# Staging of gate prefetch buffers and retention operand slots between the attention projection and the retention projection

A Trainium2 kernel in Tile, reviewed for correctness before it was run.

## The reference

~~~python
import jax
import jax.numpy as jnp
from jax import lax
import numpy as np
D_MODEL = 1024
BATCH = 1
SEQ = 1024
DEPTH = 1
ATT_GROUPS = ((128, 1), (512, 4), (2048, 16))
ATT_HEADS_PER_GROUP = 4
ATT_HEADS = ATT_HEADS_PER_GROUP * len(ATT_GROUPS)
ATT_HEAD_DIM = 128
ATT_BLOCK = 128
ATT_W = ATT_HEADS * ATT_HEAD_DIM
ATT_OUT_W = ATT_HEADS_PER_GROUP * ATT_HEAD_DIM
RET_HEADS = 4
RET_QK_DIM = D_MODEL // RET_HEADS
RET_V_DIM = 2 * D_MODEL // RET_HEADS
RET_QK_W = RET_HEADS * RET_QK_DIM
RET_V_W = RET_HEADS * RET_V_DIM
RET_CHUNK = 128
D_FF = 4 * D_MODEL
IN_SPLITS = (ATT_W, ATT_W, ATT_W, RET_QK_W, RET_QK_W, RET_V_W, RET_V_W, D_MODEL, D_MODEL)
IN_W = sum(IN_SPLITS)
EPS = 1e-6
kernel_name = 'hybrid_dilated_attention_retention_block'
def rmsnorm(x, g):
    xf = x.astype(jnp.float32)
    y = xf * lax.rsqrt(jnp.mean(xf * xf, axis=-1, keepdims=True) + EPS)
    return (y * g.astype(jnp.float32)).astype(x.dtype)
def alibi_slopes(n_heads):
    return jnp.asarray(2.0 ** (-8.0 * np.arange(1, n_heads + 1, dtype=np.float32) / n_heads), dtype=jnp.float32)
def dilated_group(q, k, v, slopes, window, dilation):
    B, S, H, Dh = q.shape
    span = dilation * ATT_BLOCK
    s_pad = -(-S // span) * span
    L = s_pad // dilation
    nb = L // ATT_BLOCK
    reach = window // dilation
    def to_blocks(t):
        t = jnp.pad(t, ((0, 0), (0, s_pad - S), (0, 0), (0, 0)))
        t = t.reshape(B, L, dilation, H, Dh).transpose(0, 2, 3, 1, 4)
        return t.reshape(B, dilation, H, nb, ATT_BLOCK, Dh)
    def with_prev(t):
        prev = jnp.pad(t, ((0, 0), (0, 0), (0, 0), (1, 0), (0, 0), (0, 0)))[:, :, :, :-1]
        return jnp.concatenate([prev, t], axis=4)
    qb = to_blocks(q)
    kb = with_prev(to_blocks(k))
    vb = with_prev(to_blocks(v))
    s = jnp.einsum('brhnqd,brhnkd->brhnqk', qb, kb, preferred_element_type=jnp.float32) * (Dh ** -0.5)
    qi = jnp.arange(ATT_BLOCK)[:, None]
    kj = jnp.arange(2 * ATT_BLOCK)[None, :]
    dist = ATT_BLOCK + qi - kj
    blk = jnp.arange(nb)[:, None, None]
    valid = (dist >= 0) & (dist <= reach) & ((blk - 1) * ATT_BLOCK + kj >= 0)
    bias = -slopes[:, None, None] * (dist * dilation).astype(jnp.float32)
    s = jnp.where(valid[None, None, None], s + bias[None, None, :, None], -jnp.inf)
    m = jnp.max(s, axis=-1)
    p = jnp.exp(s - m[..., None])
    den = jnp.sum(p, axis=-1)
    o = jnp.einsum('brhnqk,brhnkd->brhnqd', p, vb.astype(jnp.float32)) / den[..., None]
    lse = m + jnp.log(den)
    o = o.reshape(B, dilation, H, L, Dh).transpose(0, 3, 1, 2, 4).reshape(B, s_pad, H, Dh)[:, :S]
    lse = lse.reshape(B, dilation, H, L).transpose(0, 3, 1, 2).reshape(B, s_pad, H)[:, :S]
    return o, lse
def retention(q, k, v):
    B, S, H, dk = q.shape
    dv = v.shape[-1]
    C = RET_CHUNK
    N = S // C
    log_g = jnp.log(1.0 - 2.0 ** (-5.0 - jnp.arange(H, dtype=jnp.float32)))
    idx = jnp.arange(C, dtype=jnp.float32)
    diff = idx[:, None] - idx[None, :]
    decay = jnp.where(diff >= 0, jnp.exp(log_g[:, None, None] * jnp.maximum(diff, 0.0)), 0.0)
    xi = jnp.exp(log_g[None, :] * (idx[:, None] + 1.0))
    zeta = jnp.exp(log_g[None, :] * (C - 1.0 - idx[:, None]))
    g_chunk = jnp.exp(log_g * C)
    qc = q.astype(jnp.float32).reshape(B, N, C, H, dk)
    kc = (k.astype(jnp.float32) * (dk ** -0.5)).reshape(B, N, C, H, dk)
    vc = v.astype(jnp.float32).reshape(B, N, C, H, dv)
    s = jnp.einsum('bnqhd,bnkhd->bnhqk', qc, kc) * decay[None, None]
    inner = jnp.einsum('bnhqk,bnkhv->bnqhv', s, vc)
    kz = kc * zeta[None, None, :, :, None]
    def step(state, xs):
        q_i, kz_i, v_i = xs
        cross = jnp.einsum('bqhd,bhdv->bqhv', q_i, state)
        state = state * g_chunk[None, :, None, None] + jnp.einsum('bkhd,bkhv->bhdv', kz_i, v_i)
        return state, cross
    state0 = jnp.zeros((B, H, dk, dv), jnp.float32)
    _, cross = lax.scan(step, state0, (qc.transpose(1, 0, 2, 3, 4), kz.transpose(1, 0, 2, 3, 4), vc.transpose(1, 0, 2, 3, 4)))
    cross = cross.transpose(1, 0, 2, 3, 4) * xi[None, None, :, :, None]
    return (inner + cross).reshape(B, S, H, dv)
def head_groupnorm(o, g, b):
    B, S, H, dv = o.shape
    mu = jnp.mean(o, axis=-1, keepdims=True)
    var = jnp.mean(jnp.square(o - mu), axis=-1, keepdims=True)
    y = ((o - mu) * lax.rsqrt(var + EPS)).reshape(B, S, H * dv)
    return y * g.astype(jnp.float32) + b.astype(jnp.float32)
def setup_inputs(seed: int = 0) -> dict:
    key = jax.random.key(seed)
    ks = jax.random.split(key, 14)
    def nrm(k, shape, scale):
        return scale * jax.random.normal(k, shape, jnp.float32)
    return {
        'x': nrm(ks[0], (BATCH, SEQ, D_MODEL), 1.0),
        'norm1_g': 1.0 + nrm(ks[1], (DEPTH, D_MODEL), 0.02),
        'w_in': nrm(ks[2], (DEPTH, D_MODEL, IN_W), D_MODEL ** -0.5),
        'q_norm_g': 1.0 + nrm(ks[3], (DEPTH, ATT_HEADS, ATT_HEAD_DIM), 0.02),
        'k_norm_g': 1.0 + nrm(ks[4], (DEPTH, ATT_HEADS, ATT_HEAD_DIM), 0.02),
        'ret_gn_g': 1.0 + nrm(ks[5], (DEPTH, RET_V_W), 0.02),
        'ret_gn_b': nrm(ks[6], (DEPTH, RET_V_W), 0.02),
        'w_proj_a': nrm(ks[7], (DEPTH, ATT_OUT_W, D_MODEL), ATT_OUT_W ** -0.5),
        'w_proj_b': nrm(ks[8], (DEPTH, RET_V_W, D_MODEL), RET_V_W ** -0.5),
        'w_out': nrm(ks[9], (DEPTH, D_MODEL, D_MODEL), D_MODEL ** -0.5),
        'norm2_g': 1.0 + nrm(ks[10], (DEPTH, D_MODEL), 0.02),
        'w_up': nrm(ks[11], (DEPTH, D_MODEL, D_FF), D_MODEL ** -0.5),
        'w_down': nrm(ks[12], (DEPTH, D_FF, D_MODEL), D_FF ** -0.5),
    }
def reference(x, norm1_g, w_in, q_norm_g, k_norm_g, ret_gn_g, ret_gn_b, w_proj_a, w_proj_b, w_out, norm2_g, w_up, w_down):
    B, S, _ = x.shape
    slopes = alibi_slopes(ATT_HEADS)
    bounds = np.cumsum((0,) + IN_SPLITS).tolist()
    for l in range(DEPTH):
        xn = rmsnorm(x, norm1_g[l])
        wl = w_in[l]
        qa, ka, va, qr, kr, vr, gr, gate_a, gate_b = [xn @ wl[:, bounds[i]:bounds[i + 1]] for i in range(len(IN_SPLITS))]
        qa = rmsnorm(qa.reshape(B, S, ATT_HEADS, ATT_HEAD_DIM), q_norm_g[l])
        ka = rmsnorm(ka.reshape(B, S, ATT_HEADS, ATT_HEAD_DIM), k_norm_g[l])
        va = va.reshape(B, S, ATT_HEADS, ATT_HEAD_DIM)
        outs, lses = [], []
        for gi, (window, dilation) in enumerate(ATT_GROUPS):
            hs = slice(gi * ATT_HEADS_PER_GROUP, (gi + 1) * ATT_HEADS_PER_GROUP)
            o, lse = dilated_group(qa[:, :, hs], ka[:, :, hs], va[:, :, hs], slopes[hs], window, dilation)
            outs.append(o)
            lses.append(lse)
        alpha = jax.nn.softmax(jnp.stack(lses, axis=0), axis=0)
        o_a = jnp.sum(alpha[..., None] * jnp.stack(outs, axis=0), axis=0).reshape(B, S, ATT_OUT_W).astype(x.dtype)
        o_r = retention(qr.reshape(B, S, RET_HEADS, RET_QK_DIM), kr.reshape(B, S, RET_HEADS, RET_QK_DIM),
                        vr.reshape(B, S, RET_HEADS, RET_V_DIM))
        o_r = (head_groupnorm(o_r, ret_gn_g[l], ret_gn_b[l]) * jax.nn.silu(gr.astype(jnp.float32))).astype(x.dtype)
        y = jax.nn.sigmoid(gate_a) * (o_a @ w_proj_a[l]) + jax.nn.sigmoid(gate_b) * (o_r @ w_proj_b[l])
        x = x + y @ w_out[l]
        xn2 = rmsnorm(x, norm2_g[l])
        x = x + jnp.square(jax.nn.relu(xn2 @ w_up[l])) @ w_down[l]
    return x
_drawn_inputs = setup_inputs
def setup_inputs(seed=0):
    import zlib
    import numpy as np
    out = dict(_drawn_inputs(seed))
    spreads = {}
    factors = {'norm1_g': 3.518,
     'q_norm_g': 8.0,
     'k_norm_g': 8.0,
     'ret_gn_g': 8.0,
     'ret_gn_b': 8.0,
     'norm2_g': 11.417}
    for name, (base, spread) in spreads.items():
        noise = np.random.default_rng([zlib.crc32(name.encode()), seed]).standard_normal(out[name].shape)
        drawn = base * np.exp(spread * noise) if base else spread * noise
        out[name] = jnp.asarray(drawn.astype(out[name].dtype))
    for name, factor in factors.items():
        out[name] = (out[name] * factor).astype(out[name].dtype)
    return out
~~~

## The kernel before

This version passed the check below.

Parts that the change does not touch are left out, as marked.

~~~python
import math
from contextlib import ExitStack
import numpy as np
import concourse.bass as bass
import concourse.tile as tile
from concourse import mybir
from concourse._compat import with_exitstack
F = mybir.dt.float32
R = mybir.dt.float32r
AF = mybir.ActivationFunctionType
OP = mybir.AluOpType
PSUM = bass.MemoryType.PSUM
DRAM = bass.MemoryType.DRAM
P = 128
S = 1024
D = 1024
NT = S // P
KT = D // P
HEADS = 12
SLOTS = 4
DH = 128
RH = 4
DK = 256
DV = 512
C = 128
NF = 16
FF = 4096
UW = 1024
EPS = 1e-6
BIG = 1e30
DIL = (1, 4, 16)
class Weights:
    WB = 6
    RAW = 3
    A, B, C, D = (0, 1), (2, 3), 5, 4
# ... lines 36 to 134 left out
    def buffer(self, b):
        if b in self.places:
            return self.places[b]
        return tuple(self.wp.tile([P, UW], R, name=f"{x}{b}", bufs=1) for x in ("wh", "wl"))
    def load(self):
# ... lines 140 to 147 left out
        raw = (self.more if b == self.RAW else self.rawp).tile([P, UW], F, name=f"raw{b}", bufs=1)
# ... lines 149 to 218 left out
OPERAND = {"N1": ("A", 0), "N2": ("A", 1), "N6": ("B", 0), "N3": ("B", 1), "N5": ("C", 0), "N7": ("C", 1),
           "N4": ("D", 0)}
DOWN = ("N6", "N5", "N7", "N3", "N4", "N1", "N2")
DOWN_ORDER = (("N6", False), ("N5", False), ("N1", True), ("N7", False), ("N2", True), ("N3", False), ("N4", False))
BANK = {"N1": "a", "N2": "a", "N6": "b", "N7": "b", "N4": "b", "N5": "d", "N3": "d"}
# ... lines 224 to 233 left out
def hybrid_block(ctx: ExitStack, tc: tile.TileContext, a: dict, out: bass.AP):
    nc = tc.nc
    ctx.enter_context(tc.manual_schedule(engines={mybir.EngineType.PE}))
    def pool(stack, name, bufs, side="left", **kw):
        return stack.enter_context(tc.tile_pool(name=name, bufs=bufs, side=side, reuse_waits="tile", **kw))
# ... lines 239 to 243 left out
    dram = ctx.enter_context(tc.tile_pool(name="dram", bufs=1, space=DRAM))
    mm = ctx.enter_context(tc.tile_pool(name="mm", bufs=3, space=PSUM))
    tr = ctx.enter_context(tc.tile_pool(name="tr", bufs=2, space=PSUM))
    ms = ctx.enter_context(tc.tile_pool(name="ms", bufs=3, space=PSUM))
    acc_d = dram.tile([S, HEADS, DH + 2], F, name="acc_d")
    oa_d = dram.tile([SLOTS, P, S], F, name="oa_d")
    sg_d = dram.tile([2, KT, P, S], F, name="sg_d")
    rqk_d = dram.tile([RH, 2, 2, P, S], F, name="rqk_d")
    sr_d = dram.tile([NF, P, S], F, name="sr_d")
    on_d = dram.tile([RH, 14, P, 512], F, name="on_d")
    yl_d = dram.tile([4, P, 512], F, name="yl_d")
    pa_d = dram.tile([KT, P, S], F, name="pa_d")
    pb_d = dram.tile([KT, P, S], F, name="pb_d")
    v_d = dram.tile([3, S, 512], F, name="v_d")
    qk_d = dram.tile([HEADS, P, 2, S], F, name="qk_d")
    rs_d = dram.tile([HEADS, 2, S], F, name="rs_d")
    xs_d = dram.tile([2, P, 4 * 512], F, name="xs_d")
    h_d = dram.tile([4 * (FF // 512) + 1, P, 7, 2, P], F, name="h_d")
    y_d = dram.tile([S, D], F, name="y_d")
    def slot_of(from_):
        return from_.tile([P, 4, 512], R, name="xh"), from_.tile([P, 4, 512], R, name="xl")
    XS = {(j, i): slot_of(big) for j, i in ((0, 0), (1, 0), (1, 1))}
# ... lines 266 to 278 left out
    half = const.tile([P, 2], F, name="half")
    nc.vector.memset(half, -0.5)
    ident = const.tile([P, P], F, name="ident")
    maskT = const.tile([P, RH, P], F, name="maskT")
    rc = const.tile([P, 3, RH], F, name="rc")
    gng = const.tile([P, 2, NF], F, name="gng")
    gqk = const.tile([P, 2, HEADS], F, name="gqk")
    const.tile([P, 72], F, name="rest")
# ... lines 287 to 292 left out
    W = Weights(nc, rawp, wp, split)
# ... lines 294 to 298 left out
    NA, NG, NQ = HEADS, KT, 2 * RH
# ... lines 300 to 310 left out
    NU, RING = FF // 256, 10
    W.add_units("up", [a["w_up"][j] for j in range(NU)])
    NC = FF // 512
# ... lines 314 to 318 left out
    def product(tag, j, name, unit, operands, pu, result):
# ... lines 320 to 322 left out
        if fresh:
            u[bank] = mm.tile([P, 512], F, name="mm")
# ... lines 325 to 334 left out
        if name == "N1":
            u["b"] = ms.tile([P, 512], F, name="ms")
# ... lines 337 to 339 left out
        elif name == "N6":
            u["u2"] = pu().tile([P, 512], F, name="u2")
            nc.scalar.activation(u["u2"], ps, AF.Copy)
        elif name == "N7":
            u["u3"] = pu().tile([P, 512], F, name="u3")
# ... lines 345 to 356 left out
    def put_transposed(xn, t, q):
        pt = tr.tile([P, 4, P], F, name="tr")
# ... lines 359 to 372 left out
    def load_heads(s, i, p2b, nt=4):
        at = p2b.tile([P, nt, 3, DH + 2], F, name="at", bufs=1)
# ... lines 375 to 383 left out
    def weigh(p2b, at, st):
        nt = at.shape[1]
        w = st["w"] = p2b.tile([P, 6, nt], F, name="w")
        st["o"] = p2b.tile([P, nt, DH], F, name="oa")
# ... lines 388 to 408 left out
    def turn_mixed(s, i, p2b, st):
        nt = st["o"].shape[1]
        pt = tr.tile([P, 4, P], F, name="tr")
        for t in range(nt):
            nc.tensor.transpose(pt[:, t, :], st["o"][:, t, :], ident)
        ot = p2b.tile([P, nt * P], F, name="oaT")
# ... lines 415 to 428 left out
    g1 = cp.tile([P, D], F, name="g1")
    row = px.tile([P, D], F, name="xn", bufs=3)
    ones = cp.tile([1, P], F, name="ones")
    xts = {}
    def load_x(t):
        xts[t] = px.tile([P, D], F, name="xt", bufs=3)
        nc.sync.dma_start(xts[t], a["x"][t * P:(t + 1) * P, :])
    xts[0] = px.tile([P, D], F, name="xt", bufs=3)
# ... lines 437 to 444 left out
    ss = px.tile([P, 4], F, name="ss")
    xn = px.tile([P, D], F, name="xn", bufs=3)
    lo, hi = halves()
    gp = [mm.tile([P, 512], F, name="mm") for _ in range(2)]
# ... lines 449 to 470 left out
    def norm1(t):
        if t not in xts:
            load_x(t)
        ss = px.tile([P, 4], F, name="ss")
        xn = px.tile([P, D], F, name="xn", bufs=3)
# ... lines 476 to 479 left out
    def values(us, ts, last, from_=mm, name="mm"):
        pm = from_.tile([P, 512], F, name=name)
# ... lines 482 to 489 left out
    def differences(k):
        x = {}
        for j, i in ((0, 0), (0, 1), (1, 1), (1, 0)):
            x[j, i] = xp.tile([P, 512], F, name=f"x{j}{i}")
# ... lines 494 to 503 left out
    for n in range(3):
        us = W.take(4)
        for t in range(NT):
# ... lines 507 to 510 left out
            if n == 1 and t == 0:
                first.close()
                ES = [slot_of(pool(gst, f"ext{i}", 1, "right")) for i in range(4)]
# ... lines 514 to 524 left out
            vt = vp.tile([P, 512], F, name="vt")
# ... lines 526 to 533 left out
    def attend(n, b, bias, qk, V, acc, core):
# ... lines 535 to 540 left out
        def scores():
            sp = tr.tile([P, 4, P], F, name="tr")[:, :nk].rearrange("p a b -> p (a b)")
# ... lines 543 to 549 left out
            s = st["p"] = core.tile([P, 2 * P], F, name="s", bufs=3)
# ... lines 551 to 558 left out
        def turned(bank):
            st["t"] = core.tile([P, 2, P], F, name="pT", bufs=2)
# ... lines 561 to 571 left out
    FIRST, EACH, PAIR = 138, 9, 2
    events = {}
    def plan_core():
# ... lines 575 to 579 left out
        def prepare(n):
            slot, g = heads[n]
            lo = P if g == 2 else 0
            bias = core.tile([P, 2 * P - lo], F, name=f"bias{lo}", bufs=1)
            late(nc.sync.dma_start(bias, a["c_bias"][g * SLOTS + slot][:, lo:]))
            tiles.setdefault(n, [None, [], {}, {}])[0] = bias
        def bring(n, c):
            x = core.tile([P, 2, 512], F, name="qk", bufs=2)
            rb = core.tile([P, 2, 512], F, name="rb", bufs=1)
# ... lines 589 to 598 left out
        def fetch(n, b):
            slot, g = heads[n]
            V = tiles[n][3][b // 2] = core.tile([P, 2, DH], F, name="V", bufs=4)
# ... lines 602 to 605 left out
        def begin(n, b):
            bias, qk, _, V = tiles[n]
            if b % 2 == 0:
                pairs[n] = core.tile([P, 2, DH + 2], F, name="acc", bufs=4)
            stages.append(attend(n, b, bias, qk, V, pairs[n], core))
        stages = []
        def turned(m):
            bank = tr.tile([P, 4, P], F, name="tr")
# ... lines 614 to 640 left out
        for s in range(SLOTS - 1):
            for i in range(NT // PAIR):
# ... lines 643 to 647 left out
                for m in range(PAIR + 1):
                    on(p + 3 + m, lambda held=held: held["parts"].pop(0)())
                on(p + 5 + PAIR, lambda held=held: pipe.at(0, held["parts"].pop(0)))
    with ExitStack() as ph:
        pu = pool(ph, "pu0", 2, "right")
        sqs = ExitStack()
        sq = pool(sqs, "sq", 2)
        pick = sq.tile([P, 63], F, name="pick", bufs=1)
        nc.vector.memset(pick, 0.0)
        nc.vector.memset(pick[:, 31:32], 1.0)
        sums, squares = {}, {}
        def square(n, f, i, sg):
            x = sq.tile([P, 512], F, name="x", bufs=10)
            nc.scalar.activation(x, sg, AF.Square)
            squares.setdefault(n, []).append((32 * (2 * f + i), x))
            if len(squares[n]) == 4:
                pipe.at(3, lambda: add(n))
        def add(n):
            if not sums:
                sums["ss"] = tr.tile([P, 4, P], F, name="tr")
            to = sums["ss"].rearrange("p a b -> p (a b)")
            for m, x in squares[n]:
                nc.tensor.matmul(to[m:m + 32], pick[:, 31 - n:63 - n], x, start=n == 0, stop=n == HEADS - 1)
            if n == HEADS - 1:
                root = sq.tile([P, 512], F, name="root", bufs=1)
                y, w = (sq.tile([P, 512], F, name=x, bufs=1) for x in ("mean", "work"))
                nc.vector.tensor_scalar(y, to, 1.0 / DH, EPS, op0=OP.mult, op1=OP.add)
                nc.scalar.activation(w, y, AF.Sqrt)
                def invert(cs):
                    tc.keep_in_program_order(nc.vector.reciprocal(root[:, cs], w[:, cs]))
                def refine():
                    nc.vector.tensor_tensor(w, root, root, op=OP.mult)
# ... lines 680 to 682 left out
                for c in range(4):
                    pipe.at(2 + c, lambda c=c: invert(slice(P * c, P * c + P)))
                pipe.at(6, refine)
                def hand(n):
# ... lines 687 to 691 left out
                for n in range(HEADS):
                    events.setdefault(99 + 3 * n, []).append(lambda n=n: hand(n))
        def result(j, f, cs, src):
            if j < NA:
                i = cs.start // 512
                r = strides(heads[j][1])
                sg = sgp.tile([P, 512], F, name="sg")
# ... lines 699 to 707 left out
            if n < 8:
                sg = sgp.tile([P, 512], F, name="sg")
                nc.scalar.activation(sg, src, AF.Sigmoid)
                nc.vector.tensor_tensor(sg, src, sg, op=OP.mult)
                nc.sync.dma_start(sr_d[2 * n + f, :, cs], sg)
                return
            if src.space == PSUM:
                sg = sgp.tile([P, 512], F, name="sg")
                nc.scalar.activation(sg, src, AF.Copy)
            n -= 8
            nc.sync.dma_start(sg_d[f, n, :, cs] if n < NG else rqk_d[(n - NG) // 2, (n - NG) % 2, f, :, cs], sg)
        unit = {}
        NIN = NA + NG + NQ + 8
        W.lag, W.pace = 2, 1
        first = W.take(4)
        for p, (j, name) in enumerate(strassen_order(NIN, True)):
            if p == FIRST - 4:
                sqs.close()
                plan_core()
            for fn in events.pop(p, []):
                fn()
            product("in", j, name, unit, operands, lambda: pu, result)
            if (j, name) == (NIN - 1, "N7"):
                start = values(first, slice(0, P), False)
        assert not events
        W.more = None
        W.lag, W.pace = 1, None
    gst.close()
    XS[0, 1] = slot_of(pool(ctx, "x01b", 1))
    SUMS = ("N1", "N2", "N5", "N4", "N7", "N3", "N6")
    work = [(d, cs) for d in range(KT) for cs in halves()]
    def loaded(from_, src, name):
        t = from_.tile([P, 512], F, name=name)
        nc.sync.dma_start(t, src)
        return t
    def load_sum(from_, c, name, h):
        raw = from_.tile([P, 2, 512], F, name="oraw")
        o = 2 * SUMS.index(name)
        nc.sync.dma_start(raw, on_d[2 * c + h, o:o + 2].rearrange("k p t -> p k t"))
        return raw
    def sigmoid(x):
        tc.keep_in_program_order(nc.scalar.activation(x, x, AF.Sigmoid))
    def part_sum(to, raw, h):
        split(*(x[:, 2 * h:2 * h + 2] for x in to), raw, True)
    ret = ExitStack()
    with ExitStack() as ph:
        comb, load = ExitStack(), ExitStack()
        pc = pool(comb, "pc", 2)
        p2 = pool(ret, "p22", 2, "right")
        p2b = pool(ph, "p22b", 2, "right")
        ready, gates = {}, []
        def load_chunk(n):
            if n >= RH * NT:
# ... lines 761 to 763 left out
            qk = [p2.tile([P, 2, P], F, name=x, bufs=3) for x in ("rqT", "rkT")]
            for i in range(2):
                (nc.scalar if n == 1 else nc.sync).dma_start(qk[i], rqk_d[h, i, :, :, ts].rearrange("f p t -> p f t"))
            sr = p2.tile([P, 4, P], F, name="sr", bufs=4)
# ... lines 768 to 771 left out
        back = [(k, i) for k in range(4) for i in range(2)]
        places = [x for i in range(2) for x in as_rows(XS[i, 0])]
        oaS = [(places[2 * p][:, i], places[2 * p + 1][:, i]) for p in range(2) for i in range(2)]
        def load_oa(s):
            raw = pr.tile([P, S], F, name="oraw")
            nc.sync.dma_start(raw, oa_d[s])
            split(*oaS[s], raw)
        for h in range(RH):
            gC = math.exp(C * math.log(1.0 - 2.0 ** (-5.0 - h)))
            us = W.take(4) if h else first
            St = p2b.tile([P, 2, DV], F, name="St", bufs=1)
            state, firsts = {}, {}
            for c in range(NT):
                ts = slice(c * P, (c + 1) * P)
                load_chunk(NT * h + c + 2)
                for _ in range(3 if back and c else 0):
                    k, i = back.pop(0) if back else (None, None)
                    if i is not None:
                        nc.sync.dma_start(XS[0, 1][i][:, k].bitcast(F), xs_d[i][:, 512 * k:512 * k + 512])
                qT, kT, sr = ready.pop(NT * h + c)
                it = {}
                def decay(c=c, h=h, it=it, qT=qT, kT=kT):
                    sp = ms.tile([P, 512], F, name="ms")
                    for f in range(2):
                        nc.tensor.matmul(sp[:, :P], kT[:, f], qT[:, f], start=(f == 0), stop=(f == 1))
                    sm = p2b.tile([P, P], F, name="sm")
                    nc.vector.tensor_tensor(sm, sp[:, :P], maskT[:, h, :], op=OP.mult)
                    it["s"] = p2.tile([P, P], R, name="smh", bufs=3), p2.tile([P, P], R, name="sml", bufs=3)
                    split(*it["s"], sm)
                    if c > 0:
                        it["q"] = p2.tile([P, 2, P], R, name="qh", bufs=3), p2.tile([P, 2, P], R, name="ql", bufs=3)
                        split(*it["q"], qT)
                    if c < NT - 1:
                        pt = tr.tile([P, 4, P], F, name="tr")
                        for f in range(2):
                            nc.tensor.transpose(pt[:, f, :], kT[:, f], ident)
                        kzh = p2b.tile([P, 2, P], R, name="kzh", bufs=3)
                        kzl = p2b.tile([P, 2, P], R, name="kzl", bufs=3)
# ... lines 810 to 813 left out
                def output(c=c, h=h, it=it, state=state):
                    po = ms.tile([P, 512], F, name="ms")
                    terms = [(*it["s"], *it["v"])]
                    if c > 0:
                        for f in range(2):
                            terms.append((it["q"][0][:, f, :], it["q"][1][:, f, :], state["h"][:, f, :],
                                          state["l"][:, f, :]))
                    pipe.group(po, terms)
                    on = p2.tile([P, DV], F, name="on")
                    nc.scalar.activation(on, po, AF.Copy)
                    st = p2.tile([P, 12], F, name="st")
# ... lines 825 to 831 left out
                def update(c=c, it=it, St=St, state=state, gC=gC):
                    if c == NT - 1:
                        return
                    for f in range(2):
                        pu = ms.tile([P, 512], F, name="ms")
# ... lines 837 to 841 left out
                    state["h"] = p2.tile([P, 2, DV], R, name="Sh", bufs=1)
                    state["l"] = p2.tile([P, 2, DV], R, name="Sl", bufs=1)
                    for f in range(2):
                        split(state["h"][:, f, :], state["l"][:, f, :], St[:, f, :])
                def put_sums(h, c, row, x):
                    cut = slice((c % 4) * P, (c % 4 + 1) * P)
                    nc.sync.dma_start(on_d[h, row:row + x.shape[1], :, cut].rearrange("f p t -> p f t"), x)
                def turn_o(c=c, h=h, it=it, sr=sr, firsts=firsts):
                    pt = tr.tile([P, 4, P], F, name="tr")
# ... lines 851 to 853 left out
                    onT = p2.tile([P, 4, P], F, name="onE" if early else "onT", bufs=5 if early else 2)
# ... lines 855 to 864 left out
                    n6 = p2.tile([P, 2, P], F, name="n6")
# ... lines 866 to 878 left out
                it["v"] = p2.tile([P, DV], R, name="vh", bufs=3), p2.tile([P, DV], R, name="vl", bufs=3)
                split(*it["v"], pm)
                pipe.at(1, output, update)
                pipe.at(2 if h < RH - 1 or c < NT - 2 else 3, turn_o)
                if (h, c) == (2, 1):
                    comb.close()
                    pr = pool(load, "pr", 3)
                    pm2 = pool(load, "pm2", 4)
                if h < 2:
                    if c == 1:
# ... lines 889 to 891 left out
                    mix_next()
                if h == RH - 1 and c >= 4:
                    load_oa(c - 4)
                if h == RH - 1 and 3 <= c < NT - 1:
                    d, cs = work[c - 3]
                    gates.append(loaded(pm2, sg_d[0, d, :, cs], "s0"))
                if h == RH - 1 and c == NT - 1:
                    W.lag, W.pace = 2, 1
                    raws = [(name, g, load_sum(pr, 0, name, g), -3) for name, g in (("N5", 0), ("N5", 1), ("N7", 0))]
    with ExitStack() as ph:
        ES, e1, exts = None, ExitStack(), ExitStack()
        OPB = [{"N5": XS[0, 1], "N7": XS[1, 1]}, {}]
        waiting = [("N7", 1)] + [(name, h) for name in ("N1", "N2", "N4", "N6") for h in range(2)]
        spare = []
        sigmoid(gates[0])
        for n, (d, cs) in enumerate(work):
            if not cs.start:
                ua, = W.take(1)
                uh, ul = W[ua]
            if len(gates) == n + 3 and n + 3 < len(work):
                e, es = work[n + 3]
                gates.append(loaded(pm2, sg_d[0, e, :, es], "s0"))
            for _ in range(2 if len(gates) < n + 8 else 0):
                if spare:
                    e, es = work[len(gates)]
                    gates.append(spare.pop(0))
                    nc.sync.dma_start(gates[-1], sg_d[0, e, :, es])
            pp = ms.tile([P, 512], F, name="ms")
            pipe.step(pp, [(uh[:, k * P:(k + 1) * P], ul[:, k * P:(k + 1) * P], oaS[k][0][:, cs], oaS[k][1][:, cs])
                           for k in range(SLOTS)], {SLOTS - 1: lambda: W.free(ua)} if cs.start else None)
            if n < len(work) - 1:
                s0 = gates[n + 1]
                if s0 in places:
                    gates[n + 1] = pm2.tile([P, 512], F, name="s0")
                tc.keep_in_program_order(nc.scalar.activation(gates[n + 1], s0, AF.Sigmoid))
            nc.vector.tensor_tensor(gates[n], gates[n], pp, op=OP.mult)
            nc.sync.dma_start(pa_d[d, :, cs], gates[n])
            if ES is None and not pipe.due:
                ret.close()
                more = pool(body, "more", 1, "right")
                W.more = more
                ext = pool(exts, "ext", 3, "right")
                ES = [slot_of(ext) for _ in range(3)] + [slot_of(pool(e1, "ext1", 1, "right"))]
                places = [x[:, k].bitcast(F) for x in ES[3] for k in range(4)]
                spare = list(places)
                OPB[0].update({"N1": ES[0], "N2": ES[1], "N6": ES[3], "N4": ES[2], "N3": XS[0, 0]})
                OPB[1].update({"N1": XS[1, 0], "N2": ES[0], "N6": ES[1], "N5": ES[3], "N7": XS[0, 1],
                               "N4": XS[1, 1], "N3": ES[2]})
            if raws and raws[0][0] in OPB[0] and raws[0][3] <= n - 2:
                name, h, raw, _ = raws.pop(0)
                part_sum(OPB[0][name], raw, h)
            if waiting and waiting[0][0] in OPB[0] and (n % 2 or n > 11) and len(raws) < 3:
                name, h = waiting.pop(0)
                raws.append((name, h, load_sum(pr, 0, name, h), n))
        for name, h, raw, _ in raws:
            part_sum(OPB[0][name], raw, h)
        assert not waiting
        load.close()
        YS = [XS[0, 0], XS[1, 0], ES[0], ES[1]]
        pub = pool(ph, "pub", 1)
        class parts:
            @staticmethod
            def tile(shape, dtype, name):
                return pub.tile(shape, dtype, name=name, bufs=2 if name == "u2" else 1)
        pm3 = pool(ph, "pm3", 10)
        order = [(0, "N1"), (1, "N1"), (0, "N2"), (1, "N2")]
        for j in range(6):
            order += [(j, "N6"), (j + 2, "N1"), (j, "N5"), (j, "N7"), (j + 2, "N2"), (j, "N4"), (j, "N3")]
        order += [(6, "N6"), (6, "N5"), (6, "N7"), (7, "N6"), (6, "N4"), (7, "N5"), (7, "N7"), (6, "N3"), (7, "N4"),
                  (7, "N3")]
        results = [(j, *{"N2": (0, 0), "N7": (1, 1), "N4": (1, 0), "N3": (0, 1)}[name])
                   for j, name in order if name in ("N2", "N7", "N4", "N3")]
        ahead, late = {}, {}
        def fetch(n):
            if n >= len(results):
                return
            j, f, i = results[n]
            d, cs = 2 * (j % 4) + f, halves()[i]
            if j < 4 and f:
                return
            srcs = [sg_d[1], pa_d] if j < 4 else [sg_d[1], pb_d] + [pa_d] * f
            ahead[n] = [loaded(pm3, src[d, :, cs], "s") for src in srcs]
        def keep(j, f, cs, y):
            yh, yl = (x[:, f, cs] for x in as_rows(YS[j - 4]))
            split(yh, yl, y)
        def result(j, f, cs, src):
            n = results.index((j, f, cs.start // 512))
            fetch(n + 2)
            if n + 1 in ahead:
                sigmoid(ahead[n + 1][0])
            if n not in ahead:
                y = src
                if src.space == PSUM:
                    y = pm3.tile([P, 512], F, name="s")
                    nc.scalar.activation(y, src, AF.Copy)
                nc.sync.dma_start(pb_d[2 * j + f, :, cs], y)
                return
            sgb, y, *pa = ahead.pop(n)
            if pa:
                nc.vector.tensor_tensor(y, y, src, op=OP.add)
# ... lines 992 to 996 left out
            if j < 4:
                nc.sync.dma_start(pb_d[2 * j + f, :, cs], y)
            elif f or cs.start:
                keep(j, f, cs, y)
            else:
                nc.sync.dma_start(yl_d[j - 4], y)
        after = {(3, "N1"): "N2", (3, "N2"): "N6", (3, "N6"): "N5", (3, "N5"): "N7", (3, "N7"): "N4", (3, "N4"): "N3"}
        free = {(3, "N3"): 4, (7, "N1"): 5, (7, "N2"): 6, (7, "N6"): 7}
        fetched = {order[order.index(at) - 3]: u for at, u in free.items()}
        todo, unit = [(c, name, k) for c, name in ((0, "N3"),) for k in range(4)], {}
        begun = []
        def load_part(c, name, k):
            return loaded(pm3, on_d[2 * c + k // 2, 2 * SUMS.index(name) + k % 2], "s")
        fetch(0)
        fetch(1)
        sigmoid(ahead[0][0])
        for i, (j, name) in enumerate(order):
            product("pb", j, name, unit, OPB[j // 4], lambda: parts, result)
            todo += [(1, after[j, name], k) for k in range(4) if (j, name) in after]
            if (j, name) == (1, "N6"):
                todo += [(1, "N1", k) for k in range(4)]
            while begun and begun[0][0] <= i - 3:
                _, c, op, k, raw = begun.pop(0)
                split(*(x[:, k] for x in OPB[c][op]), raw)
            while todo and len(begun) < 6 and (len(begun) < 2 or begun[-2][0] < i):
                begun.append((i, *todo[0], load_part(*todo.pop(0))))
            if (j, name) in free:
                u = free[j, name]
                lo, _ = halves()
                keep(u, 0, lo, late.pop(u))
            if (j, name) in fetched:
                u = fetched[j, name]
                late[u] = loaded(pm3, yl_d[u - 4], "s")
        assert not todo and not begun and not late
        W.lag, W.pace = 0, None
        W.pump()
        e1.close()
    OP7 = {"N1": XS[0, 1], "N2": XS[1, 1], "N6": ES[2], "N3": YS[0], "N5": YS[1], "N7": YS[2], "N4": YS[3]}
    norm2 = ExitStack()
    with ExitStack() as ph:
        cp = pool(norm2, "cp5", 1)
        pn = pool(norm2, "pn5", 2)
        g2 = cp.tile([P, D], F, name="g2")
        nc.sync.dma_start(g2, bcast_row(a["norm2_g"]))
        ssq = cp.tile([P, NT, 4], F, name="ssq")
# ... lines 1042 to 1044 left out
        def turn_xn(xn, t, q):
            pt = tr.tile([P, 4, P], F, name="tr")
# ... lines 1047 to 1050 left out
            if t < 4:
                x = kept[q, t] = pn.tile([P, 4, P], F, name=f"x{q}")
# ... lines 1053 to 1056 left out
            if q == 0:
                x2 = kept[2] = pn.tile([P, 4, P], F, name="x2", bufs=2)
# ... lines 1059 to 1062 left out
            if t >= 6:
                x6, x7 = (pn.tile([P, 4, P], F, name=x) for x in ("x6", "x7"))
                nc.scalar.activation(x7, pt, AF.Copy)
                nc.vector.tensor_tensor(x6, x3, x7, op=OP.add)
                put(OP7["N6"], cut, x6)
                put(OP7["N5"], cut, x3)
                def rest():
                    tc.keep_in_program_order(nc.vector.tensor_tensor(x2, x2, x7, op=OP.subtract))
                    put(OP7["N7"], cut, x2)
                    nc.vector.tensor_tensor(x1, x1, x6, op=OP.subtract)
                    put(OP7["N4"], cut, x1)
                    put(OP7["N3"], cut, x7)
                pipe.at(3 if t == 6 else 1, rest)
                return
            put(OP7["N3"], cut, pt)
            nc.vector.tensor_tensor(x2, x2, pt, op=OP.subtract)
            nc.vector.tensor_tensor(pt, x3, pt, op=OP.add)
            put(OP7["N6"], cut, pt)
            put(OP7["N5"], cut, x3)
            put(OP7["N7"], cut, x2)
            nc.vector.tensor_tensor(x1, x1, pt, op=OP.subtract)
            put(OP7["N4"], cut, x1)
        W.limit = W.first["up"] + 3
        order = [(0, t) for t in range(NT)] + [(1, t) for t in (0, 4, 1, 5, 2, 3, 6, 7)]
        ahead = []
        def load_rows(n):
            nb, t = order[n]
            ts = slice(t * P, (t + 1) * P)
            xt = pn.tile([P, 512], F, name="xr")
            nc.sync.dma_start(xt, a["x"][ts, halves()[nb]])
            y0 = None
            if nb == 1:
                y0 = pn.tile([P, 512], F, name="y0")
                nc.sync.dma_start(y0, y_d[ts, :512])
            ahead.append((xt, y0))
        load_rows(0)
        for nb in range(2):
            us = W.take(4)
            ns = halves()[nb]
            for n, t in enumerate([t for b, t in order if b == nb]):
                ts = slice(t * P, (t + 1) * P)
                if len(ahead) < len(order):
                    load_rows(len(ahead))
                xt, y0 = ahead[NT * nb + n]
                pm = mm.tile([P, 512], F, name="mm")
                terms = []
                turned = nb == 0 and n == NT - 1
                for k in (*range(4, KT), *range(4)) if turned else range(KT):
                    wh, wl = W[us[k // 2]]
                    o = (k % 2) * 512
                    terms.append((*(x[:, k % 2, ts] for x in as_rows(YS[k // 2])), wh[:, o:o + 512], wl[:, o:o + 512]))
                ends = {2 * i + 1: (lambda u=us[i ^ 2 if turned else i]: W.free(u)) for i in range(4)} if n == NT - 1 else None
                pipe.step(pm, terms, ends)
                y = xt
# ... lines 1117 to 1119 left out
                if nb == 1:
                    nc.vector.tensor_tensor(ssq[:, t, 2:3], ssq[:, t, 0:1], ssq[:, t, 1:2], op=OP.add)
                    rsqrt(ssq[:, t, 3:4], ssq[:, t, 2:3], 1.0 / D)
                    xn = pn.tile([P, D], F, name="xn2")
                    for q, (cs, x2) in enumerate(zip(halves(), (y0, y))):
                        nc.vector.scalar_tensor_tensor(xn[:, cs], x2, ssq[:, t, 3:4], g2[:, cs],
                                                       op0=OP.mult, op1=OP.mult)
                        pipe.at(2 if n == NT - 1 else 1, lambda xn=xn, t=t, q=q: turn_xn(xn, t, q))
    W.limit = W.first["up"] + 5
    W.pump()
    last_turn = max(pipe.due) + 1
    with ExitStack() as ph:
        up_pool, early, sumst, row_parts = None, [], ExitStack(), []
        unit = {}
        def temps():
            nonlocal up_pool
            if up_pool is None:
                assert pipe.slot > last_turn
                norm2.close()
                y0 = pool(sumst, "y0", 1)
                Y.update((r, y0.tile([P, D], F, name=f"Y{r}")) for r in (0, 4))
                first = pool(sumst, "rn", 1)
                row_parts.extend(tuple(first.tile([P, 2 * P], R, name=f"r{x}{i}") for x in "hl") for i in range(4))
                up_pool = pool(ph, "p26", 2)
            return up_pool
        def result(j, f, cs, src):
            if pipe.slot <= last_turn:
                early.append((j, f, cs, src))
                return
            while early:
                result(*early.pop(0))
            q = "u3" if f and cs.start else "u2" if cs.start else ("q11", "q12")[f]
            r = src if src.space != PSUM else temps().tile([P, 512], F, name=q, bufs=2 if f else 3)
            nc.scalar.activation(r, src, AF.Relu)
            nc.scalar.activation(r, r, AF.Square)
            held[j, q] = r
            if q != "u2":
                put_operand(j, {"q11": "N1", "q12": "N2", "u3": "N4"}[q], r)
            if q == "u2":
                for name, x, y in (("N5", "u3", "u2"), ("N7", "u2", "q11"), ("N6", "q11", "N5"), ("N3", "q12", "N6")):
                    tail.append((j, name, x, y))
                    if j < NU - 1:
                        add_tail()
        held, tail = {}, []
        def add_tail():
            j, name, x, y = tail.pop(0)
            held[j, name] = temps().tile([P, 512], F, name="s", bufs=4)
            ins = nc.vector.tensor_tensor(held[j, name], held[j, x], held[j, y], op=OP.add)
            if j == NU - 1:
                tc.keep_in_program_order(ins)
            put_operand(j, name, held[j, name])
        def put_operand(j, name, x):
# ... lines 1172 to 1177 left out
        Y = {}
        def flat(name):
            return [x.rearrange("p a b -> p (a b)") for x in OP7[name]]
        raws = [x[:, :7 * 2 * P].bitcast(F) for x in flat("N1")]
        first_raw = {name: x[:, 7 * 2 * P:].bitcast(F) for name, x in zip(("N1", "N2"), flat("N1"))}
        stream = [(0, "N1"), (0, "N2")]
        for u in range(len(units)):
            stream += [(u, "N6"), (u, "N5"), (u + 1, "N1"), (u, "N7"), (u + 1, "N2"), (u, "N3"), (u, "N4")]
        stream = [(u, name) for u, name in stream if u < len(units)]
        turns = dict(run=0, parted=0)
        def load_rows(b):
# ... lines 1189 to 1192 left out
            elif b <= len(units):
                n = 5 if b == len(units) else 7
                nc.sync.dma_start(raws[(b - 1) % 3][:, :n * 2 * P], h_d[b, :, :n].rearrange("p o k q -> p (o k q)"))
        def part_rows(upto):
            while turns["parted"] < min(upto, len(stream)):
# ... lines 1198 to 1200 left out
                o = DOWN.index(name)
                src = raws[(b - 1) % 3][:, o * 2 * P:(o + 1) * 2 * P] if b else first_raw[name]
                h, l = row_parts[i % RING]
                nc.scalar.activation(h, src, AF.Copy)
# ... lines 1205 to 1209 left out
        def down(u, name):
# ... lines 1211 to 1217 left out
            if fresh:
                b[bank] = mm.tile([P, 512], F, name="mm")
# ... lines 1220 to 1225 left out
            if name == "N1":
                b["b"] = ms.tile([P, 512], F, name="ms")
                nc.scalar.activation(b["b"], ps, AF.Copy, scale=-1.0)
            else:
                r, ns, op, last = {"N2": (t, lo, OP.add, True), "N6": (t, hi, OP.subtract, False),
                                   "N5": (t + 4, hi, OP.subtract, False), "N7": (t + 4, hi, OP.add, True),
                                   "N3": (t, hi, OP.add, True), "N4": (t + 4, lo, OP.add, True)}[name]
                if c == 0 and name in ("N2", "N6", "N5", "N4"):
                    nc.scalar.activation(Y[r][:, ns], ps, AF.Copy, scale=1.0 if op == OP.add else -1.0)
                else:
                    nc.vector.tensor_tensor(Y[r][:, ns], Y[r][:, ns], ps, op=op)
                if last and c == NC - 1:
                    nc.sync.dma_start(out[r * P:(r + 1) * P, ns], Y[r][:, ns])
            if t == 3:
                W.free(("dn", c, name))
        def weight_places(name, slot):
            for i, part in enumerate("ab"):
                W.places[name + part] = [x[:, 1024 * i:1024 * i + 1024] for x in flat(slot)]
            W.free(("place", name))
        order = strassen_order(NU)
        order.remove((2, "N1"))
        order.insert(order.index((0, "N6")), (2, "N1"))
        for j, name in order:
            if (j, name) in ((1, "N2"), (0, "N5")):
                W.limit = W.limit + 1 if j else len(W.steps) - 11 * (NC - 1)
                W.pump()
                if not j:
                    W.lag, W.pace = 2, 1
            product("up", j, name, unit, OP7, temps, result)
            if j < NU - 1:
                continue
# ... lines 1257 to 1259 left out
            if name == "N2":
                part_rows(4)
                weight_places("n2", name)
            if name == "N5":
                row_parts.extend(tuple(x[:, 2 * P * i:2 * P * (i + 1)] for x in flat(name)) for i in range(6))
                part_rows(9)
            if name == "N7":
                down(0, "N1")
            if name == "N4":
# ... lines 1269 to 1273 left out
        Y.update((r, y1.tile([P, D], F, name=f"Y{r}")) for r in (1, 5))
        raws.append(y1.tile([P, 7 * 2 * P], F, name="r2"))
        W.places["y1a"] = [y1.tile([P, UW], R, name=f"y1a{x}") for x in "hl"]
        Y.update((r, y1.tile([P, D], F, name=f"Y{r}")) for r in (3, 7, 2, 6))
# ... lines 1278 to 1286 left out
    with ExitStack() as ph:
        w1 = pool(ph, "w1", 1)
        for x in "abc":
            W.places["w1" + x] = [w1.tile([P, UW], R, name=f"w1{x}{i}") for i in "hl"]
        W.free(("place", "w1"))
        px = pool(ph, "px7", 2)
        for u in range(1, len(units)):
# ... lines 1294 to 1297 left out
            if 2 <= c < 6 and t % 2 == 0:
                r = 2 * (c - 2) + t // 2
                xr = px.tile([P, D], F, name="xr")
# ... lines 1301 to 1341 left out
def _layout(x, norm1_g, w_in, q_norm_g, k_norm_g, ret_gn_g, ret_gn_b, w_proj_a, w_proj_b, w_out, norm2_g, w_up,
            w_down):
    w = np.asarray(w_in)[0]
    A, Q, K, V, G = 0, 4608, 5632, 6656, 8704
    GA, GB = 10752, 11776
# ... lines 1347 to 1373 left out
def kernel(**inputs):
# ... lines 1375 to 1378 left out
    for name, v in _layout(**inputs).items():
        arrays[f"in_{name}"] = v
        aps[name] = nc.dram_tensor(f"in_{name}", v.shape, mybir.dt.from_np(v.dtype), kind="ExternalInput").ap()
    out = nc.dram_tensor("out_0", (S, D), F, kind="ExternalOutput").ap()
# ... lines 1383 to 1387 left out
~~~

## The change

The fourth 16 KiB operand slot is not needed until a few products into the retention projection. The change therefore spends that space on a proper eight-buffer pool of prefetched gates during the attention projection, instead of lending out slices of the slot and copying them through `pm2`. The pool closes after the first two retention products, and the slot is then allocated for the `ES` operand needed latest, `N4`, while `N6` moves to a slot that exists from the start. Deferring the rest of the phase's set-up to that point lets the tensor engine run from one projection into the next without waiting for it.

~~~diff
--- before.py
+++ after.py
@@ -900,61 +900,54 @@
                     raws = [(name, g, load_sum(pr, 0, name, g), -3) for name, g in (("N5", 0), ("N5", 1), ("N7", 0))]
     with ExitStack() as ph:
         ES, e1, exts = None, ExitStack(), ExitStack()
         OPB = [{"N5": XS[0, 1], "N7": XS[1, 1]}, {}]
-        waiting = [("N7", 1)] + [(name, h) for name in ("N1", "N2", "N4", "N6") for h in range(2)]
-        spare = []
+        waiting = [("N7", 1)] + [(name, h) for name in ("N1", "N2", "N6", "N4") for h in range(2)]
+        spare, extra, gx = None, 0, ExitStack()
         sigmoid(gates[0])
         for n, (d, cs) in enumerate(work):
             if not cs.start:
                 ua, = W.take(1)
                 uh, ul = W[ua]
-            if len(gates) == n + 3 and n + 3 < len(work):
+            if len(gates) == n + 3 and n + 3 < len(work) and (spare is None or extra == 8):
                 e, es = work[n + 3]
                 gates.append(loaded(pm2, sg_d[0, e, :, es], "s0"))
             for _ in range(2 if len(gates) < n + 8 else 0):
-                if spare:
+                if spare and len(gates) < len(work):
                     e, es = work[len(gates)]
-                    gates.append(spare.pop(0))
-                    nc.sync.dma_start(gates[-1], sg_d[0, e, :, es])
+                    gates.append(loaded(spare, sg_d[0, e, :, es], "s1"))
+                    extra += 1
             pp = ms.tile([P, 512], F, name="ms")
             pipe.step(pp, [(uh[:, k * P:(k + 1) * P], ul[:, k * P:(k + 1) * P], oaS[k][0][:, cs], oaS[k][1][:, cs])
                            for k in range(SLOTS)], {SLOTS - 1: lambda: W.free(ua)} if cs.start else None)
             if n < len(work) - 1:
-                s0 = gates[n + 1]
-                if s0 in places:
-                    gates[n + 1] = pm2.tile([P, 512], F, name="s0")
-                tc.keep_in_program_order(nc.scalar.activation(gates[n + 1], s0, AF.Sigmoid))
+                sigmoid(gates[n + 1])
             nc.vector.tensor_tensor(gates[n], gates[n], pp, op=OP.mult)
             nc.sync.dma_start(pa_d[d, :, cs], gates[n])
             if ES is None and not pipe.due:
                 ret.close()
                 more = pool(body, "more", 1, "right")
                 W.more = more
                 ext = pool(exts, "ext", 3, "right")
-                ES = [slot_of(ext) for _ in range(3)] + [slot_of(pool(e1, "ext1", 1, "right"))]
-                places = [x[:, k].bitcast(F) for x in ES[3] for k in range(4)]
-                spare = list(places)
-                OPB[0].update({"N1": ES[0], "N2": ES[1], "N6": ES[3], "N4": ES[2], "N3": XS[0, 0]})
-                OPB[1].update({"N1": XS[1, 0], "N2": ES[0], "N6": ES[1], "N5": ES[3], "N7": XS[0, 1],
+                ES = [slot_of(ext) for _ in range(3)]
+                spare = pool(gx, "gates", 8, "right")
+                OPB[0].update({"N1": ES[0], "N2": ES[1], "N6": ES[2], "N3": XS[0, 0]})
+                OPB[1].update({"N1": XS[1, 0], "N2": ES[0], "N6": ES[1], "N7": XS[0, 1],
                                "N4": XS[1, 1], "N3": ES[2]})
             if raws and raws[0][0] in OPB[0] and raws[0][3] <= n - 2:
                 name, h, raw, _ = raws.pop(0)
                 part_sum(OPB[0][name], raw, h)
-            if waiting and waiting[0][0] in OPB[0] and (n % 2 or n > 11) and len(raws) < 3:
+            if waiting and waiting[0][0] in (*OPB[0], "N4") and (n % 2 or n > 11) and len(raws) < 3:
                 name, h = waiting.pop(0)
                 raws.append((name, h, load_sum(pr, 0, name, h), n))
-        for name, h, raw, _ in raws:
-            part_sum(OPB[0][name], raw, h)
         assert not waiting
-        load.close()
         YS = [XS[0, 0], XS[1, 0], ES[0], ES[1]]
-        pub = pool(ph, "pub", 1)
-        class parts:
-            @staticmethod
-            def tile(shape, dtype, name):
-                return pub.tile(shape, dtype, name=name, bufs=2 if name == "u2" else 1)
-        pm3 = pool(ph, "pm3", 10)
+        def parts():
+            class pick:
+                @staticmethod
+                def tile(shape, dtype, name):
+                    return pub.tile(shape, dtype, name=name, bufs=2 if name == "u2" else 1)
+            return pick
         order = [(0, "N1"), (1, "N1"), (0, "N2"), (1, "N2")]
         for j in range(6):
             order += [(j, "N6"), (j + 2, "N1"), (j, "N5"), (j, "N7"), (j + 2, "N2"), (j, "N4"), (j, "N3")]
         order += [(6, "N6"), (6, "N5"), (6, "N7"), (7, "N6"), (6, "N4"), (7, "N5"), (7, "N7"), (6, "N3"), (7, "N4"),
@@ -1006,13 +999,24 @@
         todo, unit = [(c, name, k) for c, name in ((0, "N3"),) for k in range(4)], {}
         begun = []
         def load_part(c, name, k):
             return loaded(pm3, on_d[2 * c + k // 2, 2 * SUMS.index(name) + k % 2], "s")
-        fetch(0)
-        fetch(1)
-        sigmoid(ahead[0][0])
         for i, (j, name) in enumerate(order):
-            product("pb", j, name, unit, OPB[j // 4], lambda: parts, result)
+            if i == 2:
+                gx.close()
+                ES.append(slot_of(pool(e1, "ext1", 1, "right")))
+                OPB[0]["N4"] = OPB[1]["N5"] = ES[3]
+                for op, h, raw, _ in raws:
+                    part_sum(OPB[0][op], raw, h)
+                load.close()
+                pub = pool(ph, "pub", 1)
+                pm3 = pool(ph, "pm3", 10)
+                fetch(0)
+                fetch(1)
+                sigmoid(ahead[0][0])
+            product("pb", j, name, unit, OPB[j // 4], parts, result)
+            if i < 2:
+                continue
             todo += [(1, after[j, name], k) for k in range(4) if (j, name) in after]
             if (j, name) == (1, "N6"):
                 todo += [(1, "N1", k) for k in range(4)]
             while begun and begun[0][0] <= i - 3:
~~~

## The check

The check is the build for the chip, then a run in the instruction-level simulator with its race detector on. The run must end, and the outputs must be finite and agree with the reference within bounds. The ways it can end:

A. it passes
B. a data race: two accesses to the same memory (SBUF, PSUM or DRAM) that nothing orders, a PSUM bank conflict among them
C. a semaphore race: a wait that different increments can meet, or an increment or clear that is not ordered with a wait and can change what the wait sees
D. deadlock or hang: instructions wait on each other for ever, whether the build finds the cycle, the simulator stops, or the run times out
E. NaN or inf turns up in an output or on the way
F. wrong values: finite, but they differ from the reference by more than the check allows
G. a read of memory that was never written or still holds another tile's data, or an access out of bounds
H. the build refuses the kernel: no space, an operand or instruction that the hardware rules do not allow, or a check of the builder such as low-precision accumulation
I. the chip stops the program with an error

## The review, before the run

**Gate pool.** `pipe.due` should empty at n=3, with seven gates loaded through `pm2`. Trips 4 to 7 add two `s1` tiles each (extra=8), and trip 8 adds one more. Nine tiles thus pass through eight slots. Gate 15 waits for gate 7. Gate 7 is consumed in trip 7, nothing it needs depends on gate 15, and Tile may schedule other ready work ahead of the blocked load. No PE instruction reads that load. No deadlock is seen.

**Counts in `waiting`/`raws`.** With ES ready at n=3, the sums are begun as follows: N7 at 1, N1 at 3 and 5, N2 at 7 and 9, N6 at 11 and 12, N4 at 13 and 14. `raws` never exceeds the three `oraw` buffers. The two N4 tiles stay until `i == 2`, because N4 is not yet in `OPB[0]`. `assert not waiting` holds.

**Pools.** `gates` is 8 × 2 KiB and `ext1` is 2 × 8 KiB, so the right side does not grow. `gx.close()` precedes the opening of `ext1`, and `load.close()` precedes `pub` and `pm3`, so stack order holds on both sides. Tile orders the slot's first writes after the gate stores to `pa_d`.

**Products 0 and 1.** Both are N1, whose visible branch takes an `ms` tile and calls neither `pu()` nor `result`. The late `pub`, `pm3`, `fetch` and `sigmoid` are therefore safe. The `continue` skips two load turns. N3 of half 0 is now loaded at i=2 and 3 and split at 5 and 6, before its use at 10. N4 is split at i=2, before its use at 9.

**Operand slots across the two contraction halves (least trusted).** The old map had `"N6": ES[3]`, `"N4": ES[2]` in `OPB[0]` and `"N5": ES[3]`, `"N3": ES[2]` in `OPB[1]`. The unchanged table `after` matched it: `(3, "N6"): "N5"` refills N6's slot once the last N6 of half 0 has run, and `(3, "N4"): "N3"` refills N4's slot.

The new map swaps N6 and N4 in half 0 (`"N6": ES[2]` and `OPB[0]["N4"] = OPB[1]["N5"] = ES[3]`). It leaves half 1's N5 on ES[3] and N3 on ES[2], and `after` is untouched. N5 is therefore still loaded after (3,N6), but it now lands on the slot that holds half 0's N4.

Indices in `order`:
- (3,N6) is 25, (5,N1) 26, (3,N5) 27, (3,N7) 28, (5,N2) 29 and (3,N4) 30.
- At 25, `todo` gains (1,N5,0..3). Two loads begin at 25 and two at 26.
- The split condition `begun[0][0] <= i - 3` fires at 28 for k=0,1 and at 29 for k=2,3. Each split writes `OPB[1]["N5"]`, which is all of ES[3] by the end of 29.
- At 30, `product("pb", 3, "N4", ..., OPB[0], ...)` reads `OPB[0]["N4"]`, the same ES[3].

The product reads half 1's N5 sums instead of half 0's N4 sums. Tile orders the splits before the matmul because that is program order. It is the same live tile, fully written, so there is no race, stale-tile read or NaN.

N4 completes quadrant (1,0) of unit 3. `pb_d[7]` for the first 512 tokens is therefore wrong by the size of the operand. `y` takes it in, and `w_out` spreads it over every output column of those tokens. With `ret_gn_g` and `ret_gn_b` scaled by 8, the error is far from rounding.

**Other refills.** N2→ES[0] after (3,N2's predecessor) (3,N1), N6→ES[1] after (3,N2), N7→XS[0,1] after (3,N5), N4→XS[1,1] after (3,N7), and N3→ES[2] after (3,N4) all follow the last reader. Only N5 does not.

Chances: A 6, B 2, C 1, D 4, E 1, F 80, G 2, H 4, I 0.
Forecast: F

## The result

The version gave wrong values.

~~~text
output 0 (1, 1024, 1024): relative error 3.240e-01 (under 2e-2 is asked for); farthest at (0, 23, 601): -226.3479461669922 for 170.17703247070312
~~~

## The repair

A later version passed the same check. Against the failing version:

~~~diff
--- before.py
+++ after.py
@@ -925,20 +925,20 @@
             nc.sync.dma_start(pa_d[d, :, cs], gates[n])
             if ES is None and not pipe.due:
                 ret.close()
                 more = pool(body, "more", 1, "right")
                 W.more = more
                 ext = pool(exts, "ext", 3, "right")
                 ES = [slot_of(ext) for _ in range(3)]
                 spare = pool(gx, "gates", 8, "right")
                 OPB[0].update({"N1": ES[0], "N2": ES[1], "N6": ES[2], "N3": XS[0, 0]})
-                OPB[1].update({"N1": XS[1, 0], "N2": ES[0], "N6": ES[1], "N7": XS[0, 1],
-                               "N4": XS[1, 1], "N3": ES[2]})
+                OPB[1].update({"N1": XS[1, 0], "N2": ES[0], "N6": ES[1], "N5": ES[2], "N7": XS[0, 1],
+                               "N4": XS[1, 1]})
             if raws and raws[0][0] in OPB[0] and raws[0][3] <= n - 2:
                 name, h, raw, _ = raws.pop(0)
                 part_sum(OPB[0][name], raw, h)
             if waiting and waiting[0][0] in (*OPB[0], "N4") and (n % 2 or n > 11) and len(raws) < 3:
                 name, h = waiting.pop(0)
                 raws.append((name, h, load_sum(pr, 0, name, h), n))
         assert not waiting
         YS = [XS[0, 0], XS[1, 0], ES[0], ES[1]]
         def parts():
@@ -998,19 +998,19 @@
         fetched = {order[order.index(at) - 3]: u for at, u in free.items()}
         todo, unit = [(c, name, k) for c, name in ((0, "N3"),) for k in range(4)], {}
         begun = []
         def load_part(c, name, k):
             return loaded(pm3, on_d[2 * c + k // 2, 2 * SUMS.index(name) + k % 2], "s")
         for i, (j, name) in enumerate(order):
             if i == 2:
                 gx.close()
                 ES.append(slot_of(pool(e1, "ext1", 1, "right")))
-                OPB[0]["N4"] = OPB[1]["N5"] = ES[3]
+                OPB[0]["N4"] = OPB[1]["N3"] = ES[3]
                 for op, h, raw, _ in raws:
                     part_sum(OPB[0][op], raw, h)
                 load.close()
                 pub = pool(ph, "pub", 1)
                 pm3 = pool(ph, "pm3", 10)
                 fetch(0)
                 fetch(1)
                 sigmoid(ahead[0][0])
             product("pb", j, name, unit, OPB[j // 4], parts, result)
~~~

## Why

**The fault.** The change exchanges the slots of `N6` and `N4` for half 0 of the retention contraction, but does not exchange the slots of the two half 1 operands that succeed them.

Before the change, `OPB[0]` had `"N6": ES[3]` and `"N4": ES[2]`, and `OPB[1]` had `"N5": ES[3]` and `"N3": ES[2]`. The table `after` fits that map: `(3, "N6"): "N5"` starts the refill of N6's slot once half 0's last N6 has run, and `(3, "N4"): "N3"` does the same for N4's slot.

The failing version has `"N6": ES[2]` and `OPB[0]["N4"] = OPB[1]["N5"] = ES[3]`, with `"N3": ES[2]` and `after` left alone. N5 is still triggered by (3, N6), but its destination now holds half 0's N4, which one product still needs.

**The order of events.** Index in `order`: four entries come first, then seven per `j`, so the entries of `j = 3` start at 25. They are (3,N6) 25, (5,N1) 26, (3,N5) 27, (3,N7) 28, (5,N2) 29, (3,N4) 30 and (3,N3) 31.

- At 25 the four N5 parts enter `todo`. Two are loaded at 25 and two at 26, since the loop admits two loads per trip.
- `begun[0][0] <= i - 3` lets the first two be split at 28 and the other two at 29. The target `OPB[c][op]` with c=1 is ES[3], so all four k of that slot are overwritten.
- At 30 `product` for (3, N4) takes `OPB[0]["N4"]`, which is ES[3], and multiplies half 1's N5 sums.

N4 finishes quadrant `(1, 0)` of unit 3. `result` stores it in `pb_d[2 * j + f]`, which is `pb_d[7]`, for the first 512 tokens. Unit 7 adds it in as the half 0 partial. The block with `w_out` mixes those 128 rows of y into all output columns of these tokens, and the second norm and the feed-forward follow. The farthest error, at `(0, 23, 601)`, is token 23, inside that range. The earlier N4 reads, at 9, 16 and 23, come before the overwrite, so only unit 3 is hit.

Nothing else objects. The tile is live and fully written, and Tile orders matmul after split because the code does. The values are finite and wrong.

**The repair.** Three lines change, in two places.
- `OPB[1]` gets `"N5": ES[2]` and loses its `"N3"` entry. N5's splits at 28 and 29 now overwrite half 0's N6, last read at 25.
- `OPB[0]["N4"] = OPB[1]["N3"] = ES[3]` puts N3 on N4's slot. N3 is triggered by (3, N4) at 30, loaded at 31 and 32 behind the last two N4 parts, split at 34 and 35, and first read by (4, N3) at 38.

Each half 1 operand that `after` refills again lands on the slot whose last half 0 reader triggers it, so `after` is right unchanged. This is a cure, and the check passed with it. Both places are needed: changing N5 alone would leave N5 and N3 on one slot (not run). No line of the repair is unrelated. The gate pool, the delayed N4 split and the late `pub` and `pm3` stay as they were and passed.

**Not settled.** The size of 3.240e-01 cannot be derived from what is printed. No run shows that tokens 512 and above were right. The body of `product` is partly left out; that N4 adds only to quadrant (1, 0) rests on the `results` table.

## On a chip

The chip would give wrong values too: the overwrite comes before the matmul in program order, so correct synchronisation preserves the mistake, and no timing could make it right. This rests on the code alone; nothing was run on a chip.

## The review in hindsight

The review was right, and for the cause that the repair confirms. What decided it was setting the old slot map beside the new one and then asking of each entry in `after` whether its target's last half 0 reader had run. It then counted the trips: "Each split writes `OPB[1]["N5"]`, which is all of ES[3] by the end of 29", against the read at 30. It also derived the letter, noting that a live, fully written tile read in program order gives neither a race nor a stale-tile fault.

Its place for the damage, `pb_d[7]` for the first 512 tokens, agrees with the reported position at token 23.

One small gap: the list under "Other refills" says "Only N5 does not", yet it leaves out half 1's N1, which is loaded into XS[1,0] after (1, N6). That refill is safe. No half 0 entry of `OPB` uses XS[1,0], and its earlier content, the operand rows in `oaS`, is read only in the attention projection. The omission did not affect the forecast.

## What to carry to other kernels

When a change swaps which buffer holds which operand, look for every table that encodes the old lifetimes: the next phase's map into the same buffers and the schedule that triggers each refill. For each refill, count the trip of its first write against the trip of the last read of the buffer's former content. Tile's automatic ordering follows program order, so an overwrite placed too early in the code need not raise a race and may show only as wrong values.
